# A change to a kernel

A Trainium2 kernel in Tile. Each change is traced through the code before it is run; then its result is given, and at the end why.

## The inputs

From the reference program:

~~~python
D_MODEL = 1024
BATCH = 1
SEQ = 512
DEPTH = 1
DEC_BATCH = 8
DEC_SEQ = 4
PAST_LEN = 2048
PAGE_SIZE = 128
MIX_W = D_MODEL
ATT_W = MIX_W // 2
HG_W = MIX_W - ATT_W
ATT_DH = 64
ATT_H = ATT_W // ATT_DH
DIL_PATTERNS = ((128, 1), (512, 4), (2048, 16))
MAX_WINDOW = 2048
Q_BLOCK = 128
HG_DK = 128
HG_H = HG_W // HG_DK
HG_DV = HG_W // HG_H
HG_CHUNK = 64
N_MEM = 256
X_H = 4
X_DH = 128
X_W = X_H * X_DH
D_FF = 2816
CONV_W = 3
EPS = 1e-6
IN_COLS = 3 * ATT_W + 4 * HG_W
IN_SPLITS = (ATT_W, 2 * ATT_W, 3 * ATT_W, 3 * ATT_W + HG_W, 3 * ATT_W + 2 * HG_W, 3 * ATT_W + 3 * HG_W)
kernel_name = 'hymba_hgrn2_dilated_decoder_step'
_drawn_inputs = setup_inputs
def setup_inputs(seed: int = 0) -> dict:
    key = jax.random.key(seed)
    ks = iter(jax.random.split(key, 40))
    nrm = lambda shape, scale=1.0: jax.random.normal(next(ks), shape, jnp.float32) * scale
    gain = lambda shape: 1.0 + 0.02 * jax.random.normal(next(ks), shape, jnp.float32)
    win_buf = min(MAX_WINDOW, PAST_LEN)
    return {
        'x_prompt': nrm((BATCH, SEQ, D_MODEL)),
        'x_sample': nrm((DEC_BATCH, DEC_SEQ, D_MODEL)),
        'cache_win_k': nrm((DEPTH, DEC_BATCH, win_buf, ATT_H, ATT_DH)),
        'cache_win_v': nrm((DEPTH, DEC_BATCH, win_buf, ATT_H, ATT_DH)),
        'state_hgrn': nrm((DEPTH, DEC_BATCH, HG_H, HG_DK, HG_DV), 0.1),
        'state_ffn_conv': nrm((DEPTH, DEC_BATCH, CONV_W - 1, D_FF)),
        'cache_mem_k': nrm((DEPTH, DEC_BATCH, N_MEM, X_H, X_DH)),
        'cache_mem_v': nrm((DEPTH, DEC_BATCH, N_MEM, X_H, X_DH)),
        'mem_prompt': nrm((BATCH, N_MEM, D_MODEL)),
        'hg_lb_logits': nrm((DEPTH + 1, HG_W)),
        'norm_mix': gain((DEPTH, D_MODEL)),
        'w_in': nrm((DEPTH, D_MODEL, IN_COLS), D_MODEL ** -0.5),
        'att_out_norm': gain((DEPTH, ATT_W)),
        'hg_out_norm': gain((DEPTH, HG_W)),
        'w_out': nrm((DEPTH, MIX_W, D_MODEL), MIX_W ** -0.5),
        'norm_cross': gain((DEPTH, D_MODEL)),
        'norm_mem': gain((DEPTH, D_MODEL)),
        'w_cq': nrm((DEPTH, D_MODEL, X_W), D_MODEL ** -0.5),
        'w_ck': nrm((DEPTH, D_MODEL, X_W), D_MODEL ** -0.5),
        'w_cv': nrm((DEPTH, D_MODEL, X_W), D_MODEL ** -0.5),
        'w_co': nrm((DEPTH, X_W, D_MODEL), X_W ** -0.5),
        'norm_ffn': gain((DEPTH, D_MODEL)),
        'w_gate': nrm((DEPTH, D_MODEL, D_FF), D_MODEL ** -0.5),
        'w_up': nrm((DEPTH, D_MODEL, D_FF), D_MODEL ** -0.5),
        'conv_w': nrm((DEPTH, CONV_W, D_FF), CONV_W ** -0.5),
        'conv_b': nrm((DEPTH, D_FF), 0.01),
        'w_down': nrm((DEPTH, D_FF, D_MODEL), D_FF ** -0.5),
        'norm_final': gain((D_MODEL,)),
    }
def setup_inputs(seed=0):
    import zlib
    import numpy as np
    out = dict(_drawn_inputs(seed))
    spreads = {}
    factors = {'att_out_norm': 4.812,
     'hg_out_norm': 8.0,
     'norm_cross': 8.0,
     'norm_mem': 2.866,
     'norm_ffn': 7.433,
     'conv_b': 34.638,
     'norm_final': 30.057}
    for name, (base, spread) in spreads.items():
        noise = np.random.default_rng([zlib.crc32(name.encode()), seed]).standard_normal(out[name].shape)
        drawn = base * np.exp(spread * noise) if base else spread * noise
        out[name] = __import__('jax').numpy.asarray(drawn.astype(out[name].dtype))
    for name, factor in factors.items():
        out[name] = (out[name] * factor).astype(out[name].dtype)
    return out
~~~

## The kernel

This version passes the check below. Parts that the changes do not touch are left out, as marked.

~~~python
import math
from contextlib import ExitStack
import numpy as np
import concourse.bass as bass
import concourse.tile as tile
from concourse import mybir
from concourse._compat import with_exitstack
F32 = mybir.dt.float32
F32R = mybir.dt.float32r
AF = mybir.ActivationFunctionType
ALU = mybir.AluOpType
AX = mybir.AxisListType
D = 1024
SEQ = 512
NB = 8
TS = 4
NS = NB * TS
N = SEQ + NS
KT = D // 128
# ... lines 20 to 35 left out
NR = len(ROWS)
HALF = NR // 2
QUART = NR // 4
AHEAD = 5
CUTS = ((0, 256), (256, 288))
CUT_A, CUT_B = slice(0, 256), slice(256, N)
PACE = (1, 1, 2)
MIX_ORDER = (("h", 0), ("q", 0), ("q", 1), ("q", 2), ("q", 3), ("k", 0), ("k", 1), ("k", 2), ("k", 3), ("h", 1),
             ("v", 0), ("h", 2), ("v", 1), ("h", 3), ("v", 2), ("v", 3))
WO_ORDER = (4, 5, 6, 0, 1, 7, 2, 3)
CO_EARLY = (2, 3)
WO_HALVES = 3
WO_EARLY = 7
NCK = NR // 128
VEC_COLS = {}
CST_COLS = {}
def _span(table, name, n):
    at = sum(b - a for a, b in table.values())
    table[name] = (at, at + n)
for _n, _c in (("norm_mix", KT), ("norm_cross", KT), ("norm_mem", KT), ("norm_ffn", KT), ("norm_final", KT),
               ("att_out_norm", 4), ("hg_out_norm", 4), ("lb0", 4), ("lb1", 4), ("conv_w0", FT), ("conv_w1", FT),
               ("conv_w2", FT), ("conv_b", FT)):
    _span(VEC_COLS, _n, _c)
for _n, _c in (("ident", 128), ("ones", 128), ("blk64", 128), ("dist", 512), ("lnc", 512), ("dbias", NR + 2 * NS),
               ("mask_a", 96), ("mask_b", 96), ("mask_s", 96), ("batch", NB), ("h8", 8), ("h4", 4), ("sel8", 16),
               ("sel4", 16), ("sel32", 32), ("own", 2)):
    _span(CST_COLS, _n, _c)
NVEC = max(b for _, b in VEC_COLS.values())
NCST = max(b for _, b in CST_COLS.values())
# ... lines 65 to 71 left out
def _constants():
    c = np.zeros((128, NCST), np.float32)
    def put(name, a):
        lo, hi = CST_COLS[name]
# ... lines 76 to 80 left out
    dist = 384 + p[:, None] - np.arange(512)[None, :]
# ... lines 82 to 115 left out
class Sides:
    def __init__(self):
        self.live = []
    def add(self, gen):
        self.live.append(gen)
        return gen
    def pump(self):
        for g in list(self.live):
            if next(g, self) is self:
                self.live.remove(g)
    def drain(self, *gens):
        while any(g in self.live for g in gens):
# ... lines 128 to 134 stand in the diff
    act = ctx.enter_context(tc.tile_pool(name="act", bufs=1))
    wgt = ctx.enter_context(tc.tile_pool(name="wgt", bufs=1))
    strm_ctx = ExitStack()
    strm = strm_ctx.enter_context(tc.tile_pool(name="strm", bufs=1))
    psum = ctx.enter_context(tc.tile_pool(name="psum", bufs=1, space=bass.MemoryType.PSUM))
    ctx.enter_context(tc.manual_schedule())
    def A(name, shape=None, dt=F32):
        return act.tile(shape or [128, FW], dt, tag="a", name=name, bufs=NA)
    def R(name):
        return act.tile([128, FW], F32R, tag="a", name=name, bufs=NA)[:, :N]
    def small(name, n=1):
        return one.tile([128, n], F32, tag=f"small{n}", name=name, bufs=16)
    def PD(name):
        return psum.tile([128, 512], F32, tag="dense", name=name, bufs=2)
    def PX(name):
        return psum.tile([128, 512], F32, tag="aux", name=name, bufs=5)
    def PDEC(name):
# ... lines 152 to 164 stand in the diff
        sides.pump()
    def leave(dst, src, wait=4):
        def gen():
            for _ in range(wait):
                yield
            nc.sync.dma_start(dst, src)
        sides.add(gen())
    nc.scalar.preload_act_table_set(LN_SET)
    vec = one.tile([128, NVEC], F32, name="vec")
    cs = one.tile([128, NCST], F32, name="cs")
    eps = one.tile([128, 1], F32, name="eps")
    nc.gpsimd.memset(eps, EPS)
    def V(name, i=0):
        return vec[:, VEC_COLS[name][0] + i:VEC_COLS[name][0] + i + 1]
    def C(name):
# ... lines 180 to 189 stand in the diff
    for what, k0, k1 in FFN_ORDER:
        if what == "up":
            for j in range(k0, k1):
                specs += [w_up[j], w_gate[j]]
        else:
            if k1 == FT:
                resident.update(range(len(specs), len(specs) + KT))
            specs += [w_down[m][:, 128 * k0:128 * k1] for m in range(KT)]
    class Weights:
        def __init__(self):
            self.raw, self.hl, self.whole, self.i = {}, {}, {}, 0
        def load(self, i):
            if i < len(specs) and i not in self.raw and (i < 3 or i - 3 in self.hl):
                src = specs[i]
                if len(src.shape) == 2:
                    src = src.rearrange("p (k c) -> p k c", c=128)
                k = src.shape[1] * src.shape[2] // 128
                t = wgt.tile([128, 8, 128], F32, tag="wraw", name=f"wr{i}", bufs=3)
# ... lines 208 to 224 stand in the diff
                for hi, lo, k0, k1 in tiles:
                    n = k1 - k0
                    nc.scalar.copy(hi[:, :n, :], raw[:, k0:k1, :])
                    nc.vector.tensor_tensor(lo[:, :n, :], raw[:, k0:k1, :], hi[:, :n, :].bitcast(F32),
                                            op=ALU.subtract)
                    self.hl[i] += [(hi[:, j, :], lo[:, j, :]) for j in range(n)]
                self.whole[i] = tiles
        def take(self):
            self.load(self.i)
            self.split(self.i)
            return self.hl[self.i]
        def ahead(self):
            n = next(i for i in range(self.i, len(specs)) if i not in self.hl)
            for k in range(n + 1):
                self.load(k)
            self.split(n)
            for k in range(n, n + 4):
                self.load(k)
        def advance(self):
            for n in (1, 2, 3):
                self.load(self.i + n)
            self.split(self.i + 1)
            if self.i + 2 in resident:
                self.split(self.i + 2)
            self.i += 1
    ws = Weights()
    streams = []
    for g in range(2):
        for hf in range(2):
            for p in range(4):
                for qu in range(2):
                    k0 = HALF * hf + QUART * qu
# ... lines 257 to 266 left out
    for g in range(2):
        for c in range(2):
            for fh in range(2):
                streams.append((mv[4 * g:4 * g + 4, 128 * c:128 * c + 128, 256 * fh:256 * fh + 256]
                                .rearrange("b n d -> n b d"), 256))
    class Stream:
        def __init__(self):
            self.tiles, self.i, self.n = [], 0, 0
        def load(self):
            if self.n < len(streams):
                src, w = streams[self.n]
                t = strm.tile([128, 4, 256], F32, tag="st", name=f"st{self.n}", bufs=AHEAD)
                nc.sync.dma_start(t[:, :, :w], src)
                self.tiles.append(t)
                self.n += 1
        def take(self):
            self.load()
            t = self.tiles[self.i]
# ... lines 285 to 287 left out
    def passes(ps, w, xs, n0, n, order, between, first=True, last=True):
        for at, i in enumerate(order):
            (hi, lo), (xh, xl) = w[i], xs[i]
            for j, (a, b) in enumerate(((hi, xh), (hi, xl), (lo, xh))):
                nc.tensor.matmul(ps[:, :n], a, b[:, n0:n0 + n], start=(first and at == 0 and j == 0),
                                 stop=(last and at == len(order) - 1 and j == 2))
            if at == (len(order) + 1) // 2 - 1:
# ... lines 295 to 301 stand in the diff
                ws.advance()
            flush()
# ... lines 304 to 310 stand in the diff
        for c, cut in enumerate(cuts):
            half(w, xs, name, evac, cut, order, c == 0)
        if after is not None:
            pending.append(after)
    def dense_by_half(xs, count, name, evac, after=None, early=()):
        held = []
        for c, cut in enumerate(CUTS):
            for m in range(count):
                if c == 0:
                    held.append(ws.take())
                elif early and m in early:
                    ws.ahead()
                half(held[m], xs, f"{name}{m}", lambda ps, n0, n, m=m: evac(m, ps, n0, n), cut, None, c == 0)
                if after is not None:
                    pending.append(lambda m=m, c=c: after(m, c))
    def split_scaled(src, g, name):
        hi, lo = R(f"{name}h"), R(f"{name}l")
        nc.scalar.activation(hi, src, AF.Copy, scale=g)
        nc.vector.scalar_tensor_tensor(lo, src, g, hi.bitcast(F32), op0=ALU.mult, op1=ALU.subtract)
        return hi, lo
    def split_into(hl, src, g, c0, c1):
        hi, lo = (t[:, c0:c1] for t in hl)
        nc.scalar.activation(hi, src, AF.Copy, scale=g)
        nc.vector.scalar_tensor_tensor(lo, src, g, hi.bitcast(F32), op0=ALU.mult, op1=ALU.subtract)
    def split_plain(src, name):
        hi, lo = R(f"{name}h"), R(f"{name}l")
        nc.scalar.copy(hi, src)
        nc.vector.tensor_tensor(lo, src, hi.bitcast(F32), op=ALU.subtract)
        return hi, lo
    def rsqrt_rows(acc, c0, c1, mat, width, r, name):
        for n0, m in ((c0, c1 - c0),) if c1 - c0 <= 512 else CUTS:
            ps = PX(f"psr_{name}_{n0}")
            nc.tensor.matmul(ps[:, :m], mat, acc[:, n0:n0 + m], start=True, stop=True)
            yield
            nc.scalar.activation(r[:, n0:n0 + m], ps[:, :m], AF.Ln, bias=eps, scale=1.0 / width)
            nc.scalar.activation(r[:, n0:n0 + m], r[:, n0:n0 + m], AF.Exp, scale=-0.5)
    def at_once(gen):
        for _ in gen:
            pass
        yield from ()
    class SumSq:
        def __init__(self, name, adder=nc.vector):
            self.acc, self.name, self.adder, self.seen = A(f"acc_{name}"), name, adder, {}
        def add(self, src, n0=0):
            n = n0 + src.shape[1]
            i = self.seen[n0] = self.seen.get(n0, -1) + 1
            if i == 0:
                nc.scalar.activation(self.acc[:, n0:n], src, AF.Square)
            else:
# ... lines 360 to 439 stand in the diff
            proj_evac(out, scale, ps, n0, n)
        dense(xs, name, evac, after=(lambda: after(out)) if after else None)
        return out
    def by_token(src, name):
        ps = PX(f"pst_{name}")
        for c in range(4):
            nc.tensor.transpose(ps[:, 128 * c:128 * c + 128], src[:, 128 * c:128 * c + 128], C("ident"))
        return ps
    def by_token_s(src, out):
        nc.tensor.matmul(out, src[:, SEQ:N], C("ident"), start=True, stop=True)
    qbd = one.tile([128, NB, 4, 32], F32, tag="qbd", name="qbd_win", bufs=1)
    nc.gpsimd.memset(qbd, 0.0)
    knew = one.tile([128, 4, NS], F32, name="knew")
    vnew, vnew_in = one.tile([NS, 512], F32, name="vnew"), []
    dbias = C("dbias")
    def fill_qbd(p, q):
        for hh in range(2):
            rows = slice(64 * hh, 64 * hh + 64)
            at = 8 * p + 4 * hh
            nc.gpsimd.tensor_copy(qbd[rows, :, p, at:at + 4], q[rows, SEQ:N].rearrange("p (b t) -> p b t", t=TS))
    beats = [0]
    def pace():
        beats[0] += 1
        for _ in range(PACE[beats[0] % len(PACE)]):
# ... lines 464 to 543 left out
    def decode_finish(out):
# ... lines 545 to 562 left out
        sq, r = A("dsq"), A("dr")
# ... lines 564 to 573 left out
    def prompt_attention(p, q, k, v):
# ... lines 575 to 583 left out
        bias = [A(f"bias{p}{hh}") for hh in range(2)]
        for hh in range(2):
            nc.vector.scalar_tensor_tensor(bias[hh][:, :512], C("dist"), -(2.0 ** -(2 * p + hh + 1)), C("lnc"),
                                           op0=ALU.mult, op1=ALU.add)
# ... lines 588 to 618 left out
        def keep(qb):
            nk = 128 * qb + 128
            for hh in range(2):
# ... lines 622 to 624 left out
                else:
                    nc.scalar.copy(PT[qb, hh][:, :nk], T[qb, hh][:, :nk])
        def values(qb):
            for kt in range(qb + 1):
                sl = slice(128 * kt, 128 * kt + 128)
# ... lines 630 to 638 left out
            yield
        att, sq, r = A(f"att{p}"), A(f"asq{p}"), A(f"ar{p}")
        nc.scalar.copy(att[:, :SEQ], po)
        nc.scalar.activation(sq[:, :SEQ], po, AF.Square)
        yield
        yield
        yield from rsqrt_rows(sq, 0, SEQ, C("blk64"), 64, r, f"att{p}")
        nc.vector.tensor_tensor(att[:, :SEQ], att[:, :SEQ], r[:, :SEQ], op=ALU.mult)
        att_parts(p)
        split_into(mixed[p], att[:, :SEQ], V("att_out_norm", p), 0, SEQ)
    lbt = one.tile([128, 4, 4], F32, name="lbt")
    l0 = vec[:, VEC_COLS["lb0"][0]:VEC_COLS["lb0"][1]]
    l1 = vec[:, VEC_COLS["lb1"][0]:VEC_COLS["lb1"][1]]
    mxl, e0, e1, lb1m = (lbt[:, i, :] for i in range(4))
    def lower_bound():
        nc.vector.tensor_tensor(mxl, l0, l1, op=ALU.max)
        nc.vector.tensor_tensor(e0, l0, mxl, op=ALU.subtract)
        nc.vector.tensor_tensor(e1, l1, mxl, op=ALU.subtract)
        nc.scalar.activation(lbt[:, 1:3, :], lbt[:, 1:3, :], AF.Exp)
        yield
        nc.vector.tensor_tensor(e1, e0, e1, op=ALU.add)
        nc.vector.reciprocal(e1, e1)
        nc.vector.tensor_tensor(e0, e0, e1, op=ALU.mult)
        nc.vector.tensor_scalar(lb1m, e0, -1.0, 1.0, op0=ALU.mult, op1=ALU.add)
    mixed = [None] * 8
    def hgrn(h, f, q, gt, held):
        sq_, sg_ = A(f"hqs{h}"), A(f"hgs{h}")
        nc.scalar.activation(f[:, :N], f[:, :N], AF.Sigmoid)
        nc.scalar.activation(sq_[:, :N], q[:, :N], AF.Sigmoid)
        nc.scalar.activation(sg_[:, :N], gt[:, :N], AF.Sigmoid)
        nc.scalar.preload_act_table_set(LN_SET)
        nc.vector.tensor_scalar(f[:, :N], f[:, :N], lb1m[:, h:h + 1], e0[:, h:h + 1], op0=ALU.mult, op1=ALU.add)
        k = A(f"hk{h}")
        nc.vector.tensor_scalar(k[:, :N], f[:, :N], -1.0, 1.0, op0=ALU.mult, op1=ALU.add)
        nc.vector.scalar_tensor_tensor(q[:, :N], q[:, :N], 128.0 ** -0.5, sq_[:, :N], op0=ALU.mult, op1=ALU.mult)
        G = A(f"hG{h}")
        nc.gpsimd.memset(G[:, :N], 1.0)
        yield
        nc.vector.scalar_tensor_tensor(gt[:, :N], gt[:, :N], V("hg_out_norm", h), sg_[:, :N], op0=ALU.mult,
                                       op1=ALU.mult)
        bank_b = PX(f"psB{h}")
# ... lines 680 to 686 left out
        def diag_sample(lhs, rhs, slot):
            nc.tensor.matmul(bank_b[:NS, 384 + 32 * slot:416 + 32 * slot], lhs[:, SEQ:N], rhs[:, SEQ:N], start=True,
                             stop=True)
        def level_ops(w):
            n = N if w <= 2 else SEQ
            def half(t, i):
                return t[:, :n].rearrange("p (b s w) -> p b s w", s=2, w=w)[:, :, i, :]
            kq = A(f"kq{h}_{w}")
# ... lines 695 to 705 left out
        def level_products(w, kq):
# ... lines 707 to 709 left out
            elif w <= 16:
                if "a" not in bank:
                    bank["a"] = PX(f"psA{h}")
                diag_blocks(kq, kq, bank["a"], {4: 0, 8: 1, 16: 2}[w])
            elif w == 32:
                bank["l"] = PX(f"psL{h}")
                for c in range(4):
                    for j in (0, 64):
                        t0 = 128 * c + j
                        nc.tensor.matmul(bank["l"][j:j + 32, 128 * c + j + 32:128 * c + j + 64], kq[:, t0:t0 + 32],
                                         kq[:, t0 + 32:t0 + 64], start=True, stop=True)
            else:
                for c in range(4):
                    t0 = 128 * c
                    nc.tensor.matmul(bank["l"][0:64, t0 + 64:t0 + 128], kq[:, t0:t0 + 64], kq[:, t0 + 64:t0 + 128],
                                     start=True, stop=True)
        yield
        diag_blocks(k, q, bank_b, 0)
        diag_sample(k, q, 0)
        kq = level_ops(1)
        yield
        tmp, tmp2 = A(f"htm{h}"), A(f"htn{h}")
        v4 = lambda t: t[:, :384].rearrange("p (l c t) -> p l c t", l=3, c=4)
        m4 = lambda m: m.rearrange("p (l t) -> p l t", l=3)[:, :, None, :].to_broadcast([128, 3, 4, 32])
        sml = A(f"hsm{h}")
        ats = sml[:NS, 256:352]
        vs, ks = sml[:NS, 0:128], sml[:NS, 128:256]
        for i, w in enumerate(LEVELS):
            if w == 4:
                nc.vector.tensor_tensor(v4(tmp), v4(bank_b), m4(C("mask_b")), op=ALU.mult)
                nc.vector.tensor_tensor(ats, bank_b[:NS, 384:480], C("mask_s")[:NS, :], op=ALU.mult)
            if w == 32:
                nc.scalar.copy(vs, bank["a"][:NS, 384:512])
                nc.vector.tensor_tensor(v4(tmp2), v4(bank["a"]), m4(C("mask_a")), op=ALU.mult)
# ... lines 744 to 747 left out
            if w == 16:
                by_token_s(held["v"], bank["a"][:NS, 384:512])
            if i + 1 < len(LEVELS):
                kq = level_ops(LEVELS[i + 1])
            if w == 64:
                ftot, ftots = small(f"ftot{h}", 4), small(f"ftots{h}", 8)
                nc.vector.tensor_copy(ftot, f[:, 127:SEQ:128])
                nc.vector.tensor_copy(ftots, f[:, SEQ + 3:N:4])
# ... lines 756 to 819 left out
        nc.scalar.copy(o[:, :SEQ], po)
        pos = pin[:, 384:512]
        nc.tensor.matmul(pos[:, :NS], vs, ats[:, :32], start=True, stop=False)
        for i in range(2):
            nc.tensor.matmul(pos[:, :NS], inter[:, i, :], C("sel32"), start=False, stop=i == 1)
        yield
        nc.scalar.copy(o[:, SEQ:N], pos[:, :NS])
        for i in range(2):
            pu = PX(f"psu{h}{i}")
# ... lines 829 to 837 left out
    def hgrn_norm(h, o, gt):
        sq = A(f"hsq{h}")
        nc.scalar.activation(sq[:, :N], o[:, :N], AF.Square)
        nc.vector.tensor_tensor(o[:, :N], o[:, :N], gt[:, :N], op=ALU.mult)
        r = A(f"hr{h}")
        yield
# ... lines 844 to 849 stand in the diff
    mems, mem_acc = [], []
    def memory_in():
        acc = SumSq("mem")
        mem_acc.append(acc.acc)
        mraw = []
        for i in range(4):
# ... lines 856 to 858 left out
            mraw.append(m)
            yield
        for i in range(4):
            m, hi_lo = mraw[i], (R(f"mmh{i}"), R(f"mml{i}"))
            for a in range(2):
                cut = slice(256 * a, 256 * a + 256)
                split_into(hi_lo, m[:, cut], V("norm_mem", 2 * i + a), 256 * a, 256 * a + 256)
                mems.append(tuple(t[:, cut] for t in hi_lo))
                acc.add(m[:, cut])
                yield
    kT, prompts, hg = [], [], []
    def project_k(p):
        def after(k):
            leave(kT_out[128 * p:128 * p + 128, :], k[:, :N])
            nc.gpsimd.tensor_copy(knew[:, p, :], k[:, SEQ:N])
        kT.append(proj_in(f"k{p}", after=after))
    def project_v(p):
        def after(v):
            leave(vT_out[128 * p:128 * p + 128, :], v[:, :N])
            prompts.append(sides.add(prompt_attention(p, qT[p], kT[p], v)))
# ... lines 879 to 890 stand in the diff
        q = proj_in(f"hq{h}")
        proj_in(f"hg{h}", after=lambda gt: hg.append(sides.add(hgrn(h, f, q, gt, held))))
        proj_in(f"hv{h}", after=lambda v: held.update(v=v))
    decode = None
    for what, i in MIX_ORDER:
        if what == "h" and i == 3:
            mem_side = sides.add(memory_in())
        if what == "q":
            project_q(i)
            if i == 3:
                flush()
                decode = sides.add(decode_attention())
        elif what == "k":
            project_k(i)
        elif what == "v":
# ... lines 906 to 908 left out
    sides.drain(mem_side)
    r_mem = A("r_mem")
    r_tok = one.tile([128, 4], F32, name="r_tok")
    def mem_norm():
        ps = PX("psr_mem")
        nc.tensor.matmul(ps[:, :NMEM], C("ones"), mem_acc[0][:, :NMEM], start=True, stop=True)
# ... lines 915 to 917 left out
        for dst, src in ((r_mem[:, :NMEM], ps[:, :NMEM]), (r_tok, ps[:, NMEM:NMEM + 4])):
# ... lines 919 to 924 left out
    for h in range(XH):
        def evac(ps, n0, n, h=h):
            nc.vector.tensor_tensor(mk[h // 2][:, h % 2, :], ps[:, :NMEM], r_mem[:, :NMEM], op=ALU.mult)
            if h % 2:
                i = h // 2
                leave(mkT_out[256 * i:256 * i + 256, :].rearrange("(h p) n -> p h n", p=128), mk[i])
# ... lines 931 to 937 left out
    for c in range(4):
        ws.take()
        hi, lo = (t.rearrange("p k c -> p (k c)") for t in ws.whole[ws.i][0][:2])
        for i in range(2):
            xh, xl = mems[2 * c + i]
            cols = slice(512 * i, 512 * i + 512)
# ... lines 944 to 954 left out
    sides.drain(*prompts[:3], *hg)
    def add_to(m):
        def evac(ps, n0, n):
            nc.vector.tensor_tensor(x[m][:, n0:n0 + n], x[m][:, n0:n0 + n], ps[:, :n], op=ALU.add)
        return evac
    class NextNorm:
        def __init__(self, gain, name):
            self.gain, self.name, self.ssq, self.r = gain, name, SumSq(name, nc.gpsimd), A(f"r_{name}")
            self.hl = [None] * KT
        def take(self, m, c):
            n0, n = CUTS[c]
            if self.hl[m] is None:
                self.hl[m] = (R(f"{self.name}{m}h"), R(f"{self.name}{m}l"))
            split_into(self.hl[m], x[m][:, n0:n0 + n], V(self.gain, m), n0, n0 + n)
            self.ssq.add(x[m][:, n0:n0 + n], n0)
        def rows(self, c, wait):
            for _ in range(wait):
                yield
            n0, n = CUTS[c]
            for _ in rsqrt_rows(self.ssq.acc, n0, n0 + n, C("ones"), D, self.r, self.name):
                pass
    cross_in = NextNorm("norm_cross", "cx")
    def advance():
        release()
        ws.advance()
        sides.pump()
    def wo_evac(m, ps, n0, n):
        add_to(m)(ps, n0, n)
        cross_in.take(m, int(n0 > 0))
    held = []
    for m in range(WO_HALVES):
        held.append((ws.take(), PX(f"ps_wo{m}_0")))
        passes(held[m][1], held[m][0], mixed, 0, CUTS[0][1], WO_ORDER[:WO_EARLY], advance, True, False)
        sides.pump()
# ... lines 989 to 995 stand in the diff
    for m, (w, ps) in enumerate(held):
        half(w, mixed, f"wo{m}", lambda ps, n0, n, m=m: wo_evac(m, ps, n0, n), CUTS[1], WO_ORDER, False)
    for m in range(WO_HALVES, KT):
        dense(mixed, f"wo{m}", lambda ps, n0, n, m=m: wo_evac(m, ps, n0, n), order=WO_ORDER)
    flush()
    r_cross = cross_in.r
    sides.add(cross_in.rows(0, 1))
    sides.add(cross_in.rows(1, 3))
    cqbd = one.tile([128, NB, 4, 32], F32, tag="qbd", name="qbd_mem", bufs=1)
    nc.gpsimd.memset(cqbd, 0.0)
    co_hl = [(R(f"coh{h}"), R(f"col{h}")) for h in range(XH)]
    def split_psum(h, ps, c0, c1):
        hi, lo = (t[:, c0:c1] for t in co_hl[h])
        nc.scalar.copy(hi, ps)
        nc.vector.tensor_tensor(lo, ps, hi.bitcast(F32), op=ALU.subtract)
    def softmax_exp(ps, pt, name):
        mx, den = small(f"cmx{name}", 2), small(f"cden{name}", 2)
        nc.vector.tensor_reduce(mx, ps.rearrange("p (a n) -> p a n", a=2), axis=AX.X, op=ALU.max, negate=True)
        for a in range(2):
            sl = slice(256 * a, 256 * a + 256)
            nc.scalar.activation(pt[:, sl], ps[:, sl], AF.Exp, bias=mx[:, a:a + 1], accum_out=den[:, a:a + 1])
        return den
    def softmax_scale(pt, den):
        nc.vector.reciprocal(den, den)
        for a, eng in ((0, nc.vector), (1, nc.gpsimd)):
            sl = slice(256 * a, 256 * a + 256)
# ... lines 1022 to 1071 left out
        ps = PX(f"ps_cp{h}{part}")
# ... lines 1073 to 1116 left out
    sides.drain(*cross[0])
    ffn_in = NextNorm("norm_ffn", "ux")
    def co_after(m, c):
        ffn_in.take(m, c)
        if m == KT - 1:
            flush()
            sides.add(ffn_in.rows(c, 4 - c))
            if c == 0:
                sides.drain(*cross[1])
# ... lines 1126 to 1140 left out
    def ffn_up(j):
# ... lines 1142 to 1148 left out
        def evac(ps, n0, n):
            if n0 == 0:
                nc.vector.tensor_tensor(ug[:, 2:2 + n], ps[:, :n], r_ffn[:, :n], op=ALU.mult)
            else:
                nc.vector.tensor_tensor(ug[:, 2 + n0:2 + SEQ], ps[:, :SEQ - n0], r_ffn[:, n0:SEQ], op=ALU.mult)
                nc.vector.tensor_tensor(seg(ug)[:, :, 2:6], by_batch(ps[:, SEQ - n0:n]), by_batch(r_ffn[:, SEQ:N]),
                                        op=ALU.mult)
        def conv():
# ... lines 1157 to 1169 left out
            nc.gpsimd.tensor_tensor(by_batch(up[:, SEQ:N]), by_batch(up[:, SEQ:N]), seg(c)[:, :, 0:4], op=ALU.mult)
            for _ in range(5):
                yield
            hid[j] = split_plain(up[:, :N], f"h{j}")
        dense(ux, f"g{j}", evac, after=lambda: sides.add(conv()))
    def ffn_down(k0, k1):
        hs = [hid[j] for j in range(k0, k1)]
        if k1 < FT:
            for m in range(KT):
                dense(hs, f"d{k0}_{m}", add_to(m))
            return
        def after(m, c):
            n0, n = CUTS[c]
            cut = slice(n0, n0 + n)
            if m < KT - 1:
                ssq3.add(x[m][:, cut], n0)
            else:
                nc.scalar.activation(last_sq[:, cut], x[m][:, cut], AF.Square)
            if m in (1, 3, 6):
                nc.scalar.activation(y_at(m, c), x[m][:, cut], AF.Copy, scale=V("norm_final", m))
# ... lines 1190 to 1196 stand in the diff
            key, i = m // 2, m % 2
        else:
            key = next(g for g, (m0, m1) in enumerate(groups) if m0 <= m < m1)
# ... lines 1200 to 1205 stand in the diff
        n0, n = CUTS[c]
        cut = slice(n0, n0 + n)
        if c == 0:
            yield
        ps = PX(f"psr_final{c}")
        for i, sq in enumerate((ssq3.acc, last_sq)):
            nc.tensor.matmul(ps[:, :n], C("ones"), sq[:, cut], start=i == 0, stop=i == 1)
        nc.scalar.activation(r_fin[:, cut], ps[:, :n], AF.Ln, bias=eps, scale=1.0 / D)
        nc.scalar.activation(r_fin[:, cut], r_fin[:, cut], AF.Exp, scale=-0.5)
# ... lines 1215 to 1217 left out
        for key, (m0, m1) in enumerate([(i, i + 2) for i in range(0, KT, 2)] if c == 0 else groups):
            for m in range(m0, m1):
                out = y_at(m, c)
                if m in (1, 3, 6):
                    nc.gpsimd.tensor_tensor(out, out, r_fin[:, cut], op=ALU.mult)
                else:
                    nc.vector.scalar_tensor_tensor(out, x[m][:, cut], V("norm_final", m), r_fin[:, cut],
                                                   op0=ALU.mult, op1=ALU.mult)
            nc.sync.dma_start(yT[128 * m0:128 * m1, cut].rearrange("(m p) n -> p m n", p=128),
                              ys[key, c][:, :m1 - m0, :])
# ... lines 1228 to 1230 left out
        for _ in range(8):
# ... lines 1232 to 1235 left out
    for what, k0, k1 in FFN_ORDER:
# ... lines 1237 to 1245 left out
    sides.drain(*sides.live)
    sides.drain(sides.add(final(1)))
_OUTS = [("yT", (D, N)), ("kT_out", (512, N)), ("vT_out", (512, N)), ("st_out", (HGH, 128, 128)),
         ("conv_out", (128, FT, 18)), ("mkT_out", (512, NMEM)), ("mv_out", (NMEM, 512)), ("ss_out", (NB, HGH, 128, 128))]
def _layout(i):
    c = np.ascontiguousarray
    def cols(v):
        return np.reshape(v, (-1, 128)).T
    def strips(w):
        w = w[0]
        k, n = w.shape[0] // 128, w.shape[1] // 128
        return c(w.reshape(k, 128, n, 128).transpose(2, 1, 0, 3))
    x = np.concatenate([i["x_prompt"][0], i["x_sample"].reshape(NS, D)], 0)
    lb = i["hg_lb_logits"]
    cw = i["conv_w"][0]
    packed = [i["norm_mix"][0], i["norm_cross"][0], i["norm_mem"][0], i["norm_ffn"][0], i["norm_final"],
              i["att_out_norm"][0], i["hg_out_norm"][0], lb[0], lb[1], cw[0], cw[1], cw[2], i["conv_b"][0]]
    kw = i["cache_win_k"][0].reshape(NB, PAST, 512)
    vw = i["cache_win_v"][0].reshape(NB, PAST, 512)
    out = {
        "xT": c(x.T), "memT": c(i["mem_prompt"][0].T),
        "kwT": c(kw[:, ROWS].transpose(0, 2, 1)), "vw": c(vw[:, ROWS]),
        "s0": c(i["state_hgrn"][0]),
        "conv_in": c(i["state_ffn_conv"][0].reshape(NB, 2, FT, 128).transpose(3, 2, 0, 1).reshape(128, FT, 16)),
        "mkT": c(i["cache_mem_k"][0].transpose(0, 2, 3, 1)),
        "mv": c(i["cache_mem_v"][0].reshape(NB, NMEM, 512)),
# ... lines 1272 to 1277 stand in the diff
        if name == "w_ck":
            out["w_cv"] = c(i["w_cv"][0])
    return out
def kernel(**inputs):
    import concourse.bacc as _bacc
    import concourse.tile as _tile
    from concourse.bass_utils import run_bass_kernel_spmd as _run
    arrays = _layout({k: np.asarray(v) for k, v in inputs.items()})
    nc = _bacc.Bacc("TRN2", target_bir_lowering=False, num_devices=1)
    args = [nc.dram_tensor(f"in_{n}", a.shape, F32, kind="ExternalInput").ap() for n, a in arrays.items()]
# ... lines 1288 to 1291 left out
    o = {n: r[f"out_{n}"] for n, _ in _OUTS}
    yT, kT, vT = o["yT"], o["kT_out"], o["vT_out"]
    conv = o["conv_out"].transpose(1, 0, 2).reshape(DFF, 18)
    c = np.ascontiguousarray
    return (
        c(yT[:, :SEQ].T).reshape(1, SEQ, D),
        c(yT[:, SEQ:].T).reshape(NB, TS, D),
        c(kT[:, :SEQ].T).reshape(1, 1, SEQ, 8, 64),
        c(vT[:, :SEQ].T).reshape(1, 1, SEQ, 8, 64),
        o["st_out"].reshape(1, 1, HGH, 128, 128),
        c(conv[:, :2].T).reshape(1, 1, 2, DFF),
# ... lines 1303 to 1309 left out
~~~

## The check

Each version is built for the chip and then run in the instruction-level simulator with its race detector on. The run must end, and the outputs must be finite and agree with the reference within bounds. A version can fail by a data race, a semaphore race, a deadlock, NaN or inf, wrong values, a read of memory that it has not written, or a refusal by the build. The simulator fills memory that was never written with NaN and refuses most reads of bytes that still belong to an earlier tile. Tile gives a tile its slot at its first write; tiles of one tag take their slots in the order in which the code first writes them, while other ready work may be reordered; a deadlock over slots is found when the kernel is built.

## Change 1, to the kernel above

~~~diff
--- before.py
+++ after.py
@@ -128,7 +128,7 @@
             self.pump()
 @with_exitstack
 def tile_decoder_step(ctx: ExitStack, tc: tile.TileContext, xT, memT, kwT, vw, s0, conv_in, mkT, mv, vecs, cst,
-                      w_in, w_out, w_cq, w_ck, w_cv, w_co, w_gate, w_up, w_down,
+                      w_first, w_in, w_out, w_cq, w_ck, w_cv, w_co, w_gate, w_up, w_down,
                       yT, kT_out, vT_out, st_out, conv_out, mkT_out, mv_out, ss_out):
     nc = tc.nc
     one = ctx.enter_context(tc.tile_pool(name="one", bufs=1))
@@ -152,13 +152,12 @@
         return psum.tile([128, 512], F32, tag="dec", name=name, bufs=1)
     sides = Sides()
     evacs, pending = [], []
-    holding = [N]
     def release():
-        while evacs and evacs[0][0] < holding[0]:
-            evacs.pop(0)[1]()
+        while evacs:
+            evacs.pop(0)()
     def flush():
         release()
-        while pending and not evacs:
+        while pending:
             pending.pop(0)()
     def step():
         flush()
@@ -180,10 +179,13 @@
         return cs[:, CST_COLS[name][0]:CST_COLS[name][1]]
     specs = []
     for what, i in MIX_ORDER:
+        if (what, i) == ("h", 0):
+            specs.append(w_in[24])
+            continue
         specs += [w_in[c + i] for c in {"q": (0,), "k": (4,), "v": (8,), "h": (16, 12, 24, 20)}[what]]
     specs += [w_ck[i] for i in range(4)]
     specs += [w_cv[256 * i:256 * i + 256, :].rearrange("(k p) c -> p k c", p=128) for i in range(4)]
-    resident = {0, 1, 2, *range(len(specs), len(specs) + WO_HALVES)}
+    resident = {*range(len(specs), len(specs) + WO_HALVES)}
     specs += [w_out[i] for i in range(8)]
     resident |= {*range(len(specs), len(specs) + 12)}
     specs += [w_cq[i] for i in range(4)] + [w_co[i] for i in range(8)]
@@ -208,17 +210,15 @@
                 dst = t[:, :k, :]
                 if src.shape[2] != 128:
                     dst = dst.rearrange("p k c -> p (k c)").rearrange("p (k c) -> p k c", c=src.shape[2])
-                for k0, k1 in ((0, 2), (2, k)) if i == 0 else ((0, src.shape[1]),):
-                    nc.sync.dma_start(dst[:, k0:k1], src[:, k0:k1])
+                nc.sync.dma_start(dst, src)
                 self.raw[i] = (t, k)
         def split(self, i):
             if i < len(specs) and i not in self.hl:
                 raw, k = self.raw[i]
                 self.hl[i] = []
                 if i in resident:
-                    cuts = (0, 2, 4, 8) if i == 0 else range(0, k + 1, 4)
-                    tiles = [(A(f"wh{i}_{c}", [128, 4, 128], F32R), A(f"wl{i}_{c}", [128, 4, 128], F32R), c, e)
-                             for c, e in zip(cuts, cuts[1:])]
+                    tiles = [(A(f"wh{i}_{c}", [128, 4, 128], F32R), A(f"wl{i}_{c}", [128, 4, 128], F32R), c, c + 4)
+                             for c in range(0, k, 4)]
                 else:
                     tiles = [(wgt.tile([128, 8, 128], F32R, tag="whi", name=f"wh{i}", bufs=2),
                               wgt.tile([128, 8, 128], F32R, tag="wlo", name=f"wl{i}", bufs=2), 0, k)]
@@ -295,7 +295,7 @@
                 between()
     def half(w, xs, name, evac, cut, order=None, advance=True):
         n0, n = cut
-        ps = (PX if holding[0] < N and len(evacs) < 4 else PD)(f"ps_{name}_{n0}")
+        ps = PD(f"ps_{name}_{n0}")
         def between():
             release()
             if advance:
@@ -304,7 +304,7 @@
             if len(xs) > 4:
                 sides.pump()
         passes(ps, w, xs, n0, n, order or range(len(xs)), between)
-        evacs.append((n0, lambda: evac(ps, n0, n)))
+        evacs.append(lambda: evac(ps, n0, n))
         sides.pump()
     def dense(xs, name, evac, cuts=CUTS, after=None, order=None):
         w = ws.take()
@@ -360,80 +360,72 @@
                 sq = A(f"sq_{self.name}_{n0}_{i}")
                 nc.scalar.activation(sq[:, n0:n], src, AF.Square)
                 self.adder.tensor_tensor(self.acc[:, n0:n], self.acc[:, n0:n], sq[:, n0:n], op=ALU.add)
-    nc.sync.dma_start(vec, vecs)
+    mid = CST_COLS["dist"][0]
     xin = [A(f"x_{i}") for i in range(KT)]
     xs = [(R(f"xm{i}h"), R(f"xm{i}l")) for i in range(KT)]
-    mid = CST_COLS["dist"][0]
-    def x_load(i, c):
-        n0, n = CUTS[c]
-        nc.sync.dma_start(xin[i][:, n0:n0 + n], xT[128 * i:128 * i + 128, n0:n0 + n])
-    def x_split(i, c):
-        n0, n = CUTS[c]
-        split_into(xs[i], xin[i][:, n0:n0 + n], V("norm_mix", i), n0, n0 + n)
-    x_load(0, 0)
-    ws.load(0)
-    for i in range(1, KT):
-        x_load(i, 0)
-    ws.load(1)
-    nc.sync.dma_start(cs[:, :mid], cst[:, :mid])
-    ws.load(2)
+    wf = [A(f"wf{i}", [128, 384]) for i in range(KT)]
+    r_mix, mix_acc = A("r_mix"), A("acc_mix")
+    def x_load(i, c0, c1):
+        nc.sync.dma_start(xin[i][:, c0:c1], xT[128 * i:128 * i + 128, c0:c1])
+    nc.sync.dma_start(vec, vecs)
     for i in range(KT):
-        x_load(i, 1)
-    for i in range(KT):
-        x_split(i, 0)
         if i == 0:
-            ws.split(0)
-    ws.load(3)
+            x_load(i, 0, 256)
+        else:
+            x_load(i, 0, N)
+        nc.sync.dma_start(wf[i], w_first[i])
+        if i == 0:
+            x_load(i, 256, N)
+        elif i == 2:
+            nc.sync.dma_start(cs[:, :mid], cst[:, :mid])
+        elif i >= 5:
+            ws.load(i - 5)
     nc.sync.dma_start(cs[:, mid:], cst[:, mid:])
     for _ in range(AHEAD - 1):
         stream.load()
-    r_mix, mix_acc = A("r_mix"), [A("acc_mix0"), A("acc_mix1")]
-    def mix_squares(c):
-        cut = slice(CUTS[c][0], sum(CUTS[c]))
-        for i in range(KT):
-            pool = i in (1, 3, 5)
-            acc = mix_acc[int(pool)][:, cut]
-            sq = A(f"sq_mix{c}_{i}")[:, cut] if i > 1 else acc
-            if pool:
-                nc.gpsimd.tensor_tensor(sq, xin[i][:, cut], xin[i][:, cut], op=ALU.mult)
-            else:
-                nc.scalar.activation(sq, xin[i][:, cut], AF.Square)
-            if i > 1:
-                (nc.gpsimd if pool else nc.vector).tensor_tensor(acc, acc, sq, op=ALU.add)
-        nc.vector.tensor_tensor(mix_acc[0][:, cut], mix_acc[0][:, cut], mix_acc[1][:, cut], op=ALU.add)
-    def mix_rows(c):
-        for _ in rsqrt_rows(mix_acc[0], CUTS[c][0], sum(CUTS[c]), C("ones"), D, r_mix, f"mix{c}"):
-            pass
-    def mix_norm():
-        holding[0] = 0
-        yield
-        yield
-        yield
-        for i in range(KT):
-            x_split(i, 1)
-        mix_squares(0)
-        yield
-        yield
-        mix_squares(1)
-        sides.add(lower_bound())
-        yield
-        yield
-        yield
-        mix_rows(0)
-        holding[0] = CUTS[1][0]
-        yield
-        yield
-        yield
-        mix_rows(1)
-        holding[0] = N
-    sides.add(mix_norm())
-    sides.pump()
+    wf_hl = []
+    for i in range(KT):
+        hi, lo = A(f"wfh{i}", [128, 384], F32R), A(f"wfl{i}", [128, 384], F32R)
+        for c0, c1 in ((0, 256), (256, N)) if i == 0 else ((0, N),):
+            split_into(xs[i], xin[i][:, c0:c1], V("norm_mix", i), c0, c1)
+            if c0 == 0:
+                nc.scalar.copy(hi, wf[i])
+                nc.vector.tensor_tensor(lo, wf[i], hi.bitcast(F32), op=ALU.subtract)
+        wf_hl.append((hi, lo))
+        sq = A(f"sq_mix{i}") if i else mix_acc
+        nc.scalar.activation(sq[:, :N], xin[i][:, :N], AF.Square)
+        if i:
+            (nc.gpsimd if i < KT - 1 else nc.vector).tensor_tensor(mix_acc[:, :N], mix_acc[:, :N], sq[:, :N],
+                                                                   op=ALU.add)
+    ws.split(0)
+    first = [A(f"h{n}0") for n in "fqg"]
+    banks = [[(PX if (t, c) != (2, 1) else PDEC)(f"ps_first{t}_{c}") for c in range(2)] for t in range(3)]
+    def first_products(k):
+        hi, lo = wf_hl[k]
+        xh, xl = xs[k]
+        for c, t in ((c, t) for c in range(2) for t in range(3)):
+            n0, n = CUTS[c]
+            cols = slice(128 * t, 128 * t + 128)
+            for j, (a, b) in enumerate(((hi, xh), (hi, xl), (lo, xh))):
+                nc.tensor.matmul(banks[t][c][:, :n], a[:, cols], b[:, n0:n0 + n], start=k == 0 and j == 0,
+                                 stop=k == KT - 1 and j == 2)
+    for k in range(KT - 1):
+        first_products(k)
+    for n0, n in CUTS:
+        ps = PD(f"psr_mix_{n0}")
+        nc.tensor.matmul(ps[:, :n], C("ones"), mix_acc[:, n0:n0 + n], start=True, stop=True)
+        nc.scalar.activation(r_mix[:, n0:n0 + n], ps[:, :n], AF.Ln, bias=eps, scale=1.0 / D)
+        nc.scalar.activation(r_mix[:, n0:n0 + n], r_mix[:, n0:n0 + n], AF.Exp, scale=-0.5)
+    first_products(KT - 1)
     def proj_evac(out, scale, ps, n0, n):
         if scale is None:
             nc.vector.tensor_tensor(out[:, n0:n0 + n], ps[:, :n], r_mix[:, n0:n0 + n], op=ALU.mult)
         else:
             nc.vector.scalar_tensor_tensor(out[:, n0:n0 + n], ps[:, :n], scale, r_mix[:, n0:n0 + n],
                                            op0=ALU.mult, op1=ALU.mult)
+    for t in range(3):
+        for c, (n0, n) in enumerate(CUTS):
+            proj_evac(first[t], None, banks[t][c], n0, n)
     def proj_in(name, scale=None, after=None):
         out = A(name)
         def evac(ps, n0, n):
@@ -844,6 +836,7 @@
         yield from rsqrt_rows(sq, 0, N, C("ones"), 128, r, f"hg{h}")
         nc.vector.tensor_tensor(o[:, :N], o[:, :N], r[:, :N], op=ALU.mult)
         mixed[4 + h] = split_plain(o[:, :N], f"om{h}")
+    sides.add(lower_bound())
     qT = []
     def project_q(p):
         qT.append(proj_in(f"q{p}", 64.0 ** -0.5, after=lambda q: fill_qbd(p, q)))
@@ -879,12 +872,8 @@
         proj_in(f"v{p}", after=after)
     def project_hgrn(h):
         held = {}
-        if not ws.i:
-            z = [A(f"h{n}{h}") for n in "fqg"]
-            def after(m, c):
-                if (m, c) == (2, 1):
-                    hg.append(sides.add(hgrn(h, *z, held)))
-            dense_by_half(xs, 3, f"hz{h}", lambda m, ps, n0, n: proj_evac(z[m], None, ps, n0, n), after)
+        if h == 0:
+            hg.append(sides.add(hgrn(h, *first, held)))
             proj_in(f"hv{h}", after=lambda v: held.update(v=v))
             return
         f = proj_in(f"hf{h}")
@@ -989,7 +978,7 @@
     sides.drain(*prompts, *hg)
     for m, (w, ps) in enumerate(held):
         passes(ps, w, mixed, 0, CUTS[0][1], WO_ORDER[WO_EARLY:], sides.pump, False, True)
-        evacs.append((0, lambda m=m, ps=ps: wo_evac(m, ps, 0, CUTS[0][1])))
+        evacs.append(lambda m=m, ps=ps: wo_evac(m, ps, 0, CUTS[0][1]))
         sides.pump()
         flush()
     sides.drain(decode)
@@ -1190,7 +1179,7 @@
             if m == KT - 1 and c == 0:
                 sides.add(final(0))
         dense_by_half(hs, KT, "dz", lambda m, ps, n0, n: add_to(m)(ps, n0, n), after)
-    ys, last_sq, groups = {}, A("sq_last"), ((0, 2), (2, 5), (5, 8))
+    ys, last_sq, groups = {}, A("sq_last"), ((0, 1), (1, 3), (3, 5), (5, 8))
     def y_at(m, c):
         n = CUTS[c][1]
         if c == 0:
@@ -1200,6 +1189,7 @@
             i = m - groups[key][0]
         if (key, c) not in ys:
             ys[key, c] = (A(f"y{key}_{c}")[:, :2 * n].rearrange("p (m n) -> p m n", m=2) if c == 0 else
+                          A(f"y{key}_{c}")[:, None, :n] if key == 0 else
                           wgt.tile([128, 3, n], F32, tag="wraw", name=f"y{key}_{c}", bufs=3))
         return ys[key, c][:, i, :]
     def final(c):
@@ -1272,6 +1262,7 @@
         "vecs": c(np.concatenate([cols(v) for v in packed], 1)),
         "cst": _constants(),
     }
+    out["w_first"] = c(strips(i["w_in"])[[16, 12, 24]].transpose(2, 1, 0, 3)).reshape(KT, 128, 384)
     for name in ("w_in", "w_out", "w_cq", "w_ck", "w_co", "w_gate", "w_up", "w_down"):
         w = strips(i[name])
         out[name] = w if name != "w_down" else w.reshape(w.shape[0], 128, -1)
~~~

### Trace

1. Hunks in order, without judgement.
 - Signature: a new DRAM argument `w_first` sits between `cst` and `w_in`.
 - `release`/`flush`: the `holding` gate goes, and `evacs` holds bare lambdas.
 - `specs`: `("h", 0)` now adds one strip, `w_in[24]`, and `resident` loses 0, 1, 2.
 - `load`/`split`: the special cases for strip 0 go.
 - `half`: every bank is now `PD`; the append has no `n0`.
 - Opening: `wf`, `wfh`, `wfl`, `mix_acc`, `first` in tag "a"; six banks from `PX` and `PDEC`; `first_products`, the row norm and six evacuations are emitted inline. `mix_norm` goes.
 - `sides.add(lower_bound())` moves to just after `hgrn_norm`.
 - `project_hgrn`: for h = 0, `hgrn` is added at once and only `hv` is projected.
 - `held` loop: append form. Tail: `groups` has four entries, and key 0 takes an "a" tile. `_layout`: `w_first` is built.

2. Does `w_first` carry the right shape and place? `strips` gives (n, 128, k, 128). Index `[16, 12, 24]` gives (3, 128, 8, 128), and `transpose(2, 1, 0, 3)` gives (8, 128, 3, 128), reshaped to (8, 128, 384). So `w_first[k][p, 128*t + c]` is strip t, contraction tile k, which is what `a[:, cols]` selects. The dictionary gets it after `cst` and before `w_in`, as the signature has it.

3. `evacs` and `holding`: both printed appends are now callables and `release` calls `evacs.pop(0)()`. `half` was the other user of `holding[0]` and no longer reads it. The forms agree.

4. PSUM for the opening. Six banks: (t, c) from (0,0) to (2,0) are five `PX` tiles, filling aux bufs=5, and (2,1) is the one `PDEC`. The two `psr_mix` tiles take dense bufs=2, so eight banks are in use of eight. Each accumulation has its own bank, starts with `k == 0 and j == 0` and stops at k = 7, j = 2. Widths are 256 and 288, within 512 fp32. No two groups share a bank, so no `first_mm` clears another group's bits, the hazard the Trainium skill's PSUM page describes. The evacuations that follow release the banks.

5. Loads and splits. Trip i = 0 loads columns 0:256, `wf[0]`, then 256:544. Trip 2 loads `cs[:, :mid]`, and `mid` is the start of "dist", so ident, ones and blk64 are inside. Trips 5, 6, 7 call `ws.load(0..2)`, allowed by `i < 3`. `xs[0]` is split in both halves before `first_products(0)`. `mix_acc` is the i = 0 square itself, then seven adds, six on gpsimd and the last on vector; all operands are in SBUF. Each read has its writer above it.

6. Tag "a": at the evacuations the named live tiles are 16 `xs`, up to 16 split weights, `r_mix` and 3 `first`, at most 36. `NA` is in a left-out line, so the total cannot be compared. `wf` and `sq` die before this and in issue order; no cycle shows.

7. Strip order. The table for "h" is `(16, 12, 24, 20)`, and for h ≥ 1 the code takes f, q, g, v in that order through `hf`, `hq`, `hg`, `hv`. The old h = 0 path took f, q, g from the first three and `hv` from 20. Now f, q, g come from `w_first`, and the sole streamed strip, consumed by `proj_in(f"hv{h}", ...)`, is `w_in[24]`. That is the gate strip again. Value head 0 would therefore be computed from gate weights; 20 is nowhere loaded for it. This is finite but wrong: `st_out` and `ss_out` for head 0 and the later outputs change.

8. Is `lower_bound` done before `hgrn(0)` needs it? It is a generator: up to its `yield` it writes `mxl`, unnormalised `e0`, `e1`, and the `Exp`. Only after the yield come `nc.vector.tensor_tensor(e0, e0, e1, op=ALU.mult)` and `nc.vector.tensor_scalar(lb1m, e0, -1.0, 1.0, ...)`. `sides.add` only appends to `live`; it runs nothing.

9. Pumps by hand. After `sides.add(lower_bound())` come definitions, then `MIX_ORDER` begins with `("h", 0)`. `project_hgrn(0)` appends `hgrn`, so `live` is [lower_bound, hgrn]. `proj_in("hv0")` reaches `half`; `passes` has eight entries and calls `between` at `at == 3`, where `len(xs) > 4` gives the first `sides.pump()`. `pump` does one `next` per generator: `lower_bound` emits its first segment, and then `hgrn` emits its first segment.

10. The first segment of `hgrn` has no yield before `nc.vector.tensor_scalar(f[:, :N], f[:, :N], lb1m[:, h:h + 1], e0[:, h:h + 1], ...)`. At that point `lb1m`, which is `lbt[:, 3, :]`, has no writer emitted: the `Exp` covers `lbt[:, 1:3, :]` only. The second segment comes at pump 2. Tile orders by program order, so the read comes before the later write on every schedule. The old code queued `lower_bound` inside `mix_norm`, several pumps before `hgrn`; that lead is gone.

11. What the read yields: `lbt` is in pool `one`, allocated once, with other columns already written, so it has its slot and its last four columns belong to no earlier tile. They hold the NaN fill. `f` becomes NaN over all 544 columns, then `k`, the level products and the state follow.

12. Tail: for c = 1, groups 1 to 3 use three `wraw` tiles of [128, 3, 288], 864 of 1024 elements, bufs=3. Key 0 uses an "a" tile viewed as [128, 1, 288], matching `m1 - m0 = 1`. It closes.

13. Weighing. Two certain faults stand: the NaN from `lb1m` in the first segment of `hgrn(0)`, and the repeated strip 24 for the value. The NaN masks the wrong strip. No earlier build failure shows, apart from the unseen `NA`. The unwritten read could be named for its cause, but the bytes lie inside a live tile, so it is expected to surface as NaN in `f` and the head 0 outputs.

Verdict before the run: it produces NaN or inf (chance of passing: 3 in 100).

### Result

The version read memory that it had not written, or went out of bounds.

~~~text
RuntimeError: Attempt to read data for sbuf tensor lbt_399 (id: 88) accessed memory that's uninitialized
~~~

## Trying a fix

Step 10 found this fault: `lbt_399` (id 88) is `lbt`, and its unwritten column group is `lb1m`. `lower_bound` must be fully emitted before `hgrn` is pumped; draining it where it is added supplies that. Step 7's wrong strip, 24 for 20, is mended too.

~~~diff
--- before.py
+++ after.py
@@ -181,5 +181,5 @@
     for what, i in MIX_ORDER:
         if (what, i) == ("h", 0):
-            specs.append(w_in[24])
+            specs.append(w_in[20])
             continue
         specs += [w_in[c + i] for c in {"q": (0,), "k": (4,), "v": (8,), "h": (16, 12, 24, 20)}[what]]
@@ -837,5 +837,5 @@
         nc.vector.tensor_tensor(o[:, :N], o[:, :N], r[:, :N], op=ALU.mult)
         mixed[4 + h] = split_plain(o[:, :N], f"om{h}")
-    sides.add(lower_bound())
+    sides.drain(sides.add(lower_bound()))
     qT = []
     def project_q(p):
~~~

At the drain only `lower_bound` should be live, so two pumps emit both its segments and `lb1m` and `e0` are final before `hgrn` reads them. It takes no slot from tag "a" and no PSUM bank. Strip 20 gives `hv0` its own weights, and `held` is filled in the first flush after that projection, as for the other heads. The message came from a run, so slots had closed. Left-out lines and a race that the early stop hid remain the risk. Chance of passing: 90 in 100.

The patched version passed the check.

The run confirms that the read of unwritten bytes is gone and that values agree; the patched version was not run on a chip. The drain cures the order. It gives up only the spreading of `lower_bound` over the pumps of the `hv0` projection; the `yield` in `lower_bound` now separates nothing. A drain in the `h == 0` branch of `project_hgrn`, before `hgrn` is added, would also do. Neither hunk was run alone.

## Why change 1 failed

Tile orders accesses to the same bytes as the generators emit them, so a write must be emitted before the read that needs it; where one pump starts two generators, the earlier in `live` has emitted only its first segment when the later begins.

The kernel before the change held `hgrn` back: its `after` ran only when evacuations gated by `holding` had drained, and `holding[0] = N` came six yields after `lower_bound` was added.

A chip would be harmed: by the code, `f` is scaled by stale bytes and offset by an `e0` that is not yet normalised. Tile's semaphores keep that order, so no wait supplies the missing write.

For the second fault, strips are consumed in the order in which `specs` lists them: the one strip left for head 0 has to be the one that its one remaining projection, `hv0`, needs.

The trace in hindsight. Steps 8 to 10 decide it, and they hold: `lb1m` has no writer before the first segment of `hgrn`. The form of the failure was misnamed. Steps 11 and 13 are false where they say "`f` becomes NaN over all 544 columns" and "it is expected to surface as NaN": the simulator refused the read itself as uninitialized, so no NaN came of it. The same holds of step 13's "the NaN from `lb1m`" and "The NaN masks the wrong strip", and of the verdict's "it produces NaN or inf": the refused read is what hid the strip.

Step 6 rested on the left-out `NA`; the patched version built and ran with it. Step 7's second fault, strip 24 used for the value, is correct by the code. No run showed it alone, because the read stopped first; the patched version takes strip 20, and its values agree.

To carry over. When a change moves a generator's start next to its consumer's, write out the pumps segment by segment and check that every column a segment of the consumer reads has a write emitted before that read; here the simulator refused a read of never-written bytes in a live tile before any NaN showed.
